# A change to a kernel

A Trainium2 kernel in raw Bass. Each change is traced through the code before it is run; then its result is given, and at the end why.

## The inputs

From the reference program:

~~~python
D_MODEL = 1024
BATCH = 1
SEQ = 128
DEPTH = 2
DEC_BATCH = 1
DEC_SEQ = 256
PAST_LEN = 128
GRID_W = 64
N_EVEN = (DEPTH + 1) // 2
N_ODD = DEPTH // 2
EPS = 1e-6
GN_EPS = 64e-5
ROPE_BASE = 10000.0
Q_BLOCK = 128
H_A = 4
DK_A = 64
DV_A = 128
ALPHA_RANK = 16
GATE_NORM = 16.0
CHUNK = 64
H_B = 8
N_B = 64
W_LORA = 64
A_LORA = 64
G_LORA = 128
H_C = 8
Q_RANK = 256
KV_RANK = 128
NOPE_C = 64
ROPE_C = 32
DV_C = 64
H_D = 4
DH_D = 64
DV_D = 128
N_EXPERTS = 16
N_GROUPS = 4
EXPERTS_PER_GROUP = N_EXPERTS // N_GROUPS
TOP_K = 2
D_FF_EXPERT = 512
MIX_WIDTH = H_A * DV_A + H_B * N_B
EVEN_SPLITS = (H_A * DK_A, H_A * DK_A, H_A * DV_A, H_A * DV_A, 2 * ALPHA_RANK,
               H_B * N_B, H_B * N_B, H_B * N_B, 2 * W_LORA, 2 * A_LORA, G_LORA)
ODD_SPLITS = (Q_RANK, KV_RANK, ROPE_C, H_D * 2 * DH_D, H_D * 2 * DH_D, H_D * DV_D)
EVEN_COLS = sum(EVEN_SPLITS)
ODD_COLS = sum(ODD_SPLITS)
kernel_name = 'hybrid_diffusion_prefix_trunk_step'
~~~

The reference program's inputs, by name, type and shape:

~~~text
x_prompt: float32 [1, 128, 1024]
x_sample: float32 [1, 256, 1024]
state_gla: float32 [1, 1, 2, 4, 64, 128]
state_rwkv: float32 [1, 1, 2, 8, 64, 64]
cache_mla_ckv: float32 [1, 1, 128, 128]
cache_mla_krope: float32 [1, 1, 128, 32]
cache_diff_k: float32 [1, 1, 4, 2, 128, 64]
cache_diff_v: float32 [1, 1, 4, 128, 128]
c: float32 [1, 1024]
c_ctx: float32 [1024]
norm_g: float32 [2, 2, 1024]
w_mod: float32 [2, 1024, 6144]
b_mod: float32 [2, 6144]
ev_w_in: float32 [1, 1024, 3488]
gla_a_up: float32 [1, 2, 16, 256]
gla_a_b: float32 [1, 2, 256]
gla_o_g: float32 [1, 128]
rw_w0: float32 [1, 2, 512]
rw_w2: float32 [1, 2, 64, 512]
rw_a0: float32 [1, 2, 512]
rw_a2: float32 [1, 2, 64, 512]
rw_g2: float32 [1, 128, 512]
rw_kk: float32 [1, 512]
rw_ka: float32 [1, 512]
rw_rk: float32 [1, 8, 64]
rw_gn_g: float32 [1, 512]
rw_gn_b: float32 [1, 512]
ev_w_out: float32 [1, 1024, 1024]
od_w_in: float32 [1, 1024, 1952]
mla_qa_g: float32 [1, 256]
mla_q_up: float32 [1, 256, 768]
mla_kva_g: float32 [1, 128]
mla_kv_up: float32 [1, 128, 1024]
mla_qn_g: float32 [1, 96]
mla_kn_g: float32 [1, 96]
diff_qn_g: float32 [1, 64]
diff_kn_g: float32 [1, 64]
diff_lam: float32 [1, 4, 64]
diff_subln_g: float32 [1, 128]
od_w_out: float32 [1, 1024, 1024]
moe_w_router: float32 [1024, 16]
moe_b_router: float32 [16]
moe_w_gate: float32 [2, 16, 1024, 512]
moe_w_up: float32 [2, 16, 1024, 512]
moe_w_down: float32 [2, 16, 512, 1024]
~~~

## The kernel

This version passes the check below. Parts that the changes do not touch are left out, as marked.

~~~python
import math
from contextlib import ExitStack
# ... lines 3 to 8 stand in the diff
P = 128
D = 1024
KD = D // P
TILES = 3
NTOK = TILES * P
# ... lines 14 to 16 left out
NE = 16
FF = 512
KF = FF // P
SLOTS = 3
CHUNK = KD * 512
EQ, EK_, EV, EG, EAL, ER, EKB, EVB, EWL, EAA, EGL, EVEN = 0, 256, 512, 1024, 1536, 1568, 2080, 2592, 3104, 3232, 3360, 3488
# ... lines 23 to 27 left out
_at = 0
for _n, _w in [("ident", 128), ("lt", 128), ("le", 128), ("gt", 128), ("ge", 128), ("half", 2),
               ("lvl0", 768), ("lvl1", 768), ("sel", 256), ("bdg", 256), ("bdr", 128), ("tie", 16),
               ("cosc", 64), ("sinc", 64), ("cosd", 128), ("sind", 128), ("one", 1)]:
# ... lines 32 to 37 stand in the diff
for _n, _w in [("gla_a_b", 512), ("rw_w0", 1024), ("rw_a0", 1024), ("rw_kk", 512), ("rw_ka", 512), ("rw_rk", 512)]:
    _R[_n] = (_at, _w)
    _at += _w
NROW_E = _at
_at = 0
for _n, _w in [("rw_gn_g", 512), ("rw_gn_b", 512), ("gla_o_g", 128)]:
# ... lines 44 to 46 left out
_at = 0
for _n, _w in [("mla_qa_g", 256), ("mla_kva_g", 128), ("mla_qn_g", 96), ("mla_kn_g", 96), ("diff_qn_g", 64),
               ("diff_kn_g", 64), ("diff_lam", 256), ("diff_subln_g", 128)]:
# ... lines 50 to 52 left out
def bc(ap, axis, n):
    a = ap.unsqueeze(axis)
    shape = list(a.shape)
    shape[axis] = n
    return a.broadcast_to(shape)
def build(nc, io, known):
    seen = {}
    count = {"pe": 0, "act": 0, "dve": 0, "pool": 0}
    with ExitStack() as ctx:
        def sb(name, cols, rows=P):
            return ctx.enter_context(nc.sbuf_tensor(name, [rows, cols], F32))
        sems = {}
        def sem(name):
            if name not in sems:
                sems[name] = ctx.enter_context(nc.semaphore(name))
            return sems[name]
        for e in count:
            sem(e)
        def tick(engine, *name):
            count[engine] += 1
            if name:
                seen[name] = (engine, count[engine])
            return sem(engine), 1
        def when(*name):
            engine, value = known.get(name, ("pe", 1)) if known is not None else ("pe", 1)
            if known and name not in known:
                raise KeyError(name)
            return sem(engine), value
        def end(engine, stage):
            seen[("end", engine, stage)] = (engine, count[engine])
        def meet(eng, me, stage, others=("pe", "act", "dve")):
            for e in others:
                if e != me:
                    s, value = when("end", e, stage)
                    if value > 0:
                        eng.wait_ge(s, value)
        PB = ctx.enter_context(nc.psum_tensor("PB", [P, 8, 512], F32))
# ... lines 90 to 93 left out
        ring = sb("ring", SLOTS * CHUNK)
        gate = sb("gate", 2 * 2 * D)
        modT = sb("modT", 96)
        mulA = sb("mulA", 2 * KD * 2)
        scT = sb("scT", 16)
# ... lines 99 to 105 stand in the diff
            s, w = _C[name]
            return cst[:, s + lo:s + (w if n is None else lo + n)]
        xv = x[:, :].rearrange("p (t d) -> p t d", t=TILES)
        hTv = hT[:, :].rearrange("p (k n) -> p k n", k=KD)
        slot = [ring[:, s * CHUNK:(s + 1) * CHUNK].rearrange("p (k n) -> p k n", k=KD) for s in range(SLOTS)]
        slot_dn = [ring[:, s * CHUNK:(s + 1) * CHUNK].rearrange("p (k n) -> p k n", k=KF) for s in range(SLOTS)]
        gatev = gate[:, :].rearrange("p (c s d) -> p c s d", c=2, s=2)
# ... lines 113 to 115 left out
        def carve(at):
            pos = [at]
            def take(words):
                a = pos[0]
                pos[0] += words
                assert pos[0] <= arena_words, pos[0]
                return arena[:, a:a + words]
            return take
        take = carve(0)
        E = take(2 * EVEN).rearrange("p (t n) -> p t n", t=2)
        rowsE = take(NROW_E)
        oG = take(2 * 512).rearrange("p (t n) -> p t n", t=2)
# ... lines 128 to 143 left out
        aup = take(512)
        w2 = take(512)
# ... lines 146 to 151 stand in the diff
        rowb = xn[0:2, :]
        take = carve(0)
# ... lines 154 to 169 left out
        qup = u0.rearrange("p (k n) -> p k n", k=2)
        prob = take(2 * 384).rearrange("p (b n) -> p b n", b=2)
# ... lines 172 to 181 stand in the diff
        stream = [("mod", (0, n), ("modp", 0, n)) for n in range(12)]
        stream += [("mix", MIX_EIN + n, ("ein", 0, n)) for n in range(7)]
        stream += [("mix", MIX_EIN + n, ("ein", 1, n)) for n in range(7)]
        stream += [("mix", MIX_EOUT + n, ("outp", 0, n)) for n in range(2)]
        first = len(stream)
# ... lines 187 to 212 stand in the diff
            owner = [None] * SLOTS
            def load(kind, src, name):
                s = where[name]
                if owner[s] is not None:
                    sp.wait_ge(*when(*owner[s]))
# ... lines 218 to 243 stand in the diff
        @block.gpsimd
        def _(pool):
            def dma(dst, src, name):
                pool.dma_start(dst, src).then_inc(sem(name), 16)
# ... lines 248 to 279 left out
            pool.wait_ge(sem("st_gla"), 8 * 16)
            pool.wait_ge(sem("st_rwkv"), 16 * 16)
# ... lines 282 to 284 left out
            for d in range(2):
                for h in range(4):
                    r = 64 * (h % 2)
                    dma(SG[r:r + 64, d, h // 2, 128 * (h % 2):128 * (h % 2) + 128], io["state_gla"][d, h], "ld_sg")
                for h in range(8):
# ... lines 290 to 295 stand in the diff
                    dma(gatev[:, c, s, :], io["b_gate"][1, s].partition_broadcast(P), "ld_bgate")
# ... lines 297 to 310 left out
            for h in range(4):
# ... lines 312 to 317 stand in the diff
            pool.wait_ge(sem("st_y"), TILES * 16)
        @block.tensor
        def _(pe):
            reader = [None] * 8
            def claim(b, *name):
                if reader[b] is not None:
                    pe.wait_ge(*when(*reader[b]))
                reader[b] = name
            def mm(out, lhsT, rhs, start=True, stop=True, **k):
                return nc.tensor.matmul(out, lhsT, rhs, start=start, stop=stop, **k)
            def tp(out, in_, n=P):
                return nc.tensor.transpose(out, in_, ident[0:n, 0:n])
            def chunk_landed(*name):
                pe.wait_ge(w_land[where[name]], landed[name])
                return slot[where[name]]
            def mods(l):
                def post(n):
                    pe.wait_ge(*when("modrow", l, n))
                    row = rowb[0:2, 512 * (n % 2):512 * (n % 2) + 512]
                    if n // 2 in (2, 5):
                        for c in range(2):
                            claim(2 + c, "gadd", l, n, c)
                            mm(PB[:, 2 + c, :], C("sel", 128 * c, 128)[0:2, :], row).then_inc(*tick("pe", "gb", l, n, c))
# ... lines 341 to 382 left out
            def gla(g, i, d):
# ... lines 384 to 387 left out
                mm(PB[:, 0, 0:256], loT[0:32, i, 3, :], aup[0:32, 256 * d:256 * d + 256]).then_inc(*tick("pe", "za", *u))
# ... lines 389 to 447 left out
            def rwkv_half(g, i, d, hf):
# ... lines 449 to 498 left out
                for n, c in enumerate((0, 1) if d == 0 else (1, 0)):
                    r = CH * c
                    if n:
                        pe.wait_ge(*when("S", *u, 0))
# ... lines 503 to 538 left out
            def states_T(name, src, wait):
                pe.wait_ge(*when(*wait)) if isinstance(wait, tuple) else pe.wait_ge(sem(wait), 16 * 16)
# ... lines 541 to 545 left out
            def even_out(g, i, t):
                pe.wait_ge(sem("ld_late"), 32 * (g + 1))
                claim(5, "omix", g, i)
                mm(PB[:, 5, :], loT[:, i, 2, :], g2w).then_inc(*tick("pe", "gm", g, i))
# ... lines 550 to 557 left out
            def router(l):
                pe.wait_ge(sem("ld_router"), 32)
# ... lines 560 to 563 left out
                for t in range(TILES):
                    for k in range(KD):
# ... lines 566 to 599 stand in the diff
                    claim(0, "cqT", t)
# ... lines 601 to 604 left out
                pe.wait_ge(sem("ld_odd"), 17 * 16)
                claim(1, "cqT", 3)
                tp(PB[:, 1, 0:128], cckv).then_inc(*tick("pe", "cT", 3))
# ... lines 608 to 641 left out
            def attend():
# ... lines 643 to 656 left out
                def scores(u):
                    q, kk, vs, n = operands(u)
                    claim(u % 2, "prob", u)
                    mm(PB[:, u % 2, 0:128 * n], q, kk).then_inc(*tick("pe", "sc", u))
# ... lines 661 to 738 left out
        def _(act):
            def step(ins, *name):
                ins.then_inc(*tick("act", *name))
                act.wait_ge(sem("act"), count["act"])
            def fn(out, in_, f, *name, **k):
                step(nc.scalar.activation(out, in_, f, **k), *name)
# ... lines 745 to 811 left out
            def even_out(g, i):
                act.wait_ge(*when("end", "dve", f"units{g}"))
# ... lines 814 to 827 stand in the diff
            for g, tiles in enumerate(((0,), (1, 2))):
# ... lines 829 to 843 left out
            for l in range(2):
                if l == 1:
# ... lines 846 to 861 left out
                    for u in range(48):
# ... lines 863 to 865 left out
                        if u >= 2:
                            act.wait_ge(*when("pT", u - 2))
                            act.wait_ge(*when("ov", u - 2))
# ... lines 869 to 873 left out
                end("act", f"mixer{l}")
# ... lines 875 to 881 stand in the diff
        def _(dve):
            V = nc.vector
            def step(ins, *name):
                ins.then_inc(*tick("dve", *name))
                dve.wait_ge(sem("dve"), count["dve"])
            def tt(out, a, b, op, *name):
                step(V.tensor_tensor(out, a, b, op), *name)
            def ts(out, a, s1, s2, op0, op1, *name):
                step(V.tensor_scalar(out, a, s1, s2, op0, op1) if op1 is not None else
                     V.tensor_scalar(out, a, s1, None, op0), *name)
            def stt(out, a, s, b, op0, op1, *name):
                step(V.scalar_tensor_tensor(out=out, in0=a, scalar=s, in1=b, op0=op0, op1=op1), *name)
            def cp(out, a, *name):
                step(V.tensor_copy(out, a), *name)
            def red(out, a, *name, op=ALU.add):
                step(V.tensor_reduce(out, a, AX.X, op), *name)
# ... lines 898 to 902 left out
            def mods(l):
                dve.wait_ge(sem("ld_bgate"), 16 * 4 * (l + 1))
                for n in range(12):
                    kind, half = n // 2, n % 2
# ... lines 907 to 943 left out
            def h8(ap, h=8):
                return ap.rearrange("p (h n) -> p h n", h=h)
# ... lines 946 to 1047 left out
            def even_out(g, i):
                dve.wait_ge(sem("ld_late"), 32 * (g + 1))
# ... lines 1050 to 1075 left out
            def residual(l):
                bank = 0
                for n in range(2):
                    for t in range(TILES):
# ... lines 1080 to 1082 left out
                        tt(tmp, PB[:, bank % 4, :], gv, ALU.mult, "outp", l, "evac", n, t)
                        xs = xv[:, t, 512 * n:512 * n + 512]
# ... lines 1085 to 1149 stand in the diff
                cos = bc(C("cos" + kind, w * (t - 1), w), 1, nh)
                sin = C("sin" + kind, w * (t - 1), w).rearrange("p (a b q) -> p a b q", a=2, b=2)
# ... lines 1152 to 1164 left out
            def odd_prepare():
                dve.wait_ge(sem("ld_odd"), 17 * 16)
# ... lines 1167 to 1238 left out
            def attend():
# ... lines 1240 to 1251 left out
                def out(u):
                    t, m = u // 16, u % 16
                    dve.wait_ge(*when("pv", u))
                    rec = small[:, 68:69]
# ... lines 1256 to 1266 left out
                for u in range(48):
# ... lines 1268 to 1272 left out
                    if u % 16 == 15:
# ... lines 1274 to 1276 left out
                        head_norm(od, h8(hd[:, 0:512], 4), 4, 128, R(rowsO, "diff_subln_g"), "dd", t)
                        ts(od, od, 1.0 - LAM_INIT, None, ALU.mult, None, "omix1", t)
# ... lines 1279 to 1286 stand in the diff
                if g == 1:
# ... lines 1288 to 1293 stand in the diff
                    step(V.memset(RH, 0.0))
                    step(V.memset(UU, 0.0))
                else:
                    dve.wait_ge(sem("ld_sg"), 8 * 16)
# ... lines 1298 to 1344 left out
def constants():
    import numpy as np
    a, b = np.arange(P)[:, None], np.arange(P)[None, :]
    same = (a // CH) == (b // CH)
    c = np.zeros((P, NCONST), np.float32)
    def put(name, v):
        s, w = _C[name]
        c[:, s:s + w] = v
    put("ident", a == b)
    put("lt", same & (a < b))
    put("le", same & (a <= b))
    put("gt", same & (a > b))
    put("ge", same & (a >= b))
    put("half", np.arange(P)[:, None] // CH == np.arange(2)[None, :])
    lv = np.concatenate([(a >> (v + 1) == b >> (v + 1)) & ((a >> v) % 2 == 0) & ((b >> v) % 2 == 1) for v in range(6)], 1)
    lv_t = np.concatenate([(a >> (v + 1) == b >> (v + 1)) & ((a >> v) % 2 == 1) & ((b >> v) % 2 == 0) for v in range(6)], 1)
    put("lvl0", lv)
    put("lvl1", lv_t)
    sel = np.zeros((P, 256))
    sel[0, 0:128] = 1
    sel[1, 128:256] = 1
    put("sel", sel)
    put("bdg", (a // 64) == (np.arange(256)[None, :] // 128))
# ... lines 1368 to 1373 stand in the diff
        tok = np.arange(256)
        ang_r = (tok // 64).astype(np.float32)[:, None] * inv
        ang_c = (tok % 64).astype(np.float32)[:, None] * inv
        ang = np.concatenate([ang_r, ang_r, ang_c, ang_c], -1).astype(np.float32)
        q = dim // 4
# ... lines 1379 to 1385 stand in the diff
        n = -(-w.shape[1] // 512) * 512
        w = np.concatenate([w, np.zeros((w.shape[0], n - w.shape[1]), w.dtype)], 1) if n != w.shape[1] else w
        return w.reshape(KD, P, n // 512, 512).transpose(2, 1, 0, 3).reshape(n // 512, P, CHUNK)
# ... lines 1389 to 1395 stand in the diff
    a["b_gate"] = np.stack([i["b_mod"][:, 2 * D:3 * D], i["b_mod"][:, 5 * D:6 * D]], 1)
# ... lines 1397 to 1423 left out
    io = {n: nc.dram_tensor(f"in_{n}", s, F32, kind="ExternalInput").ap() for n, s in shapes.items()}
    for n, s in _OUTS.items():
        io[n] = nc.dram_tensor(f"out_{n}", s, F32, kind="ExternalOutput").ap()
# ... lines 1427 to 1442 left out
~~~

## The check

Each version is built for the chip and then run in the instruction-level simulator with its race detector on. The run must end, and the outputs must be finite and agree with the reference within bounds. A version can fail by a data race, a semaphore race, a deadlock, NaN or inf, wrong values, a read of memory that it has not written, or a refusal by the build. The simulator fills memory that was never written with NaN and refuses most reads of bytes that still belong to an earlier tile.

## Change 1, to the kernel above

~~~diff
--- before.py
+++ after.py
@@ -3,6 +3,7 @@
 import concourse.bass as bass
 from concourse import mybir
 F32 = mybir.dt.float32
+I32 = mybir.dt.int32
 ALU = mybir.AluOpType
 ACT = mybir.ActivationFunctionType
 AX = mybir.AxisListType
@@ -32,6 +33,15 @@
     _C[_n] = (_at, _w)
     _at += _w
 NCONST = _at
+_M = {}
+_at = 0
+for _n, _w in [("earlier", 128), ("ones", 128), ("tri16", 256), ("row0", 16), ("extra", 80)]:
+    _M[_n] = (_at, _w)
+    _at += _w
+NMOE = _at
+CAP = P
+NX = (2 * NTOK - NE) // P
+ROWS = (NE + NX) * P
 COL_C, COL_NG, COL_BM, NCOL = 0, 16, 48, 144
 _R = {}
 _at = 0
@@ -99,7 +109,11 @@
         small = sb("small", 256)
         brout = sb("brout", 16)
         wrout = sb("wrout", KD * NE)
-        gates = sb("gates", TILES * NE)
+        gatek = sb("gatek", 2 * TILES)
+        rows_i = ctx.enter_context(nc.sbuf_tensor("rows_i", [P, 2 * TILES], I32))
+        xtab = ctx.enter_context(nc.sbuf_tensor("xtab", [P, 8], I32))
+        Xd = nc.dram_tensor("dispatched", (ROWS, D), F32, kind="Internal").ap()
+        Yd = nc.dram_tensor("expert_out", (ROWS, D), F32, kind="Internal").ap()
         arena_words = 26448
         arena = sb("arena", arena_words)
         def C(name, lo=0, n=None):
@@ -146,6 +160,7 @@
         a2 = take(512)
         rowsG = tokm.rearrange("p a n -> p (a n)")[:, 0:NROW_G]
         g2w = tokm[:, 3, :]
+        zeros = oG.rearrange("p t n -> p (t n)")
         tmpE = X4.rearrange("p h n -> p (h n)"), XT4.rearrange("p h n -> p (h n)"), T14.rearrange("p h n -> p (h n)")
         stg = G4
         xn = tokm.rearrange("p a n -> p (a n)")[:, 0:1024]
@@ -172,10 +187,24 @@
         probT = take(2 * 384).rearrange("p (b k n) -> p b k n", b=2, k=3)
         mix = u0[:, 0:1024]
         take = carve(0)
-        hid = take(2 * KF * NTOK).rearrange("p (b j n) -> p b j n", b=2, j=KF)
-        sil = take(4 * NTOK).rearrange("p (b n) -> p b n", b=4)
-        acc = take(TILES * D).rearrange("p (t d) -> p t d", t=TILES)
-        gcur = take(TILES)
+        slots_x = take(3 * CHUNK)
+        xb = take(2 * D).rearrange("p (b d) -> p b d", b=2)
+        xT = take(2 * D).rearrange("p (b n) -> p b n", b=2)
+        sil = take(2 * FF).rearrange("p (b n) -> p b n", b=2)
+        hid = take(2 * FF).rearrange("p (b n) -> p b n", b=2)
+        hidT = take(2 * FF).rearrange("p (b n) -> p b n", b=2)
+        yb = take(2 * D).rearrange("p (b d) -> p b d", b=2)
+        cmoe = take(NMOE)
+        route_w = take(1920)
+        mask = small[:, 176:224]
+        yg = slots_x[:, 0:6 * D].rearrange("p (c d) -> p c d", c=6)
+        assert 2 * D + 2 * FF == TILES * D
+        htok = arena[:, 3 * CHUNK + 2 * D:3 * CHUNK + 2 * D + TILES * D].rearrange("p (t d) -> p t d", t=TILES)
+        wslot = [[ring[:, m * CHUNK:(m + 1) * CHUNK] for m in range(3)],
+                 [slots_x[:, m * CHUNK:(m + 1) * CHUNK] for m in range(3)]]
+        def M(name):
+            a, w = _M[name]
+            return cmoe[:, a:a + w]
         def R(rows, name, lo=0, n=None):
             s, w = _R[name]
             return rows[:, s + lo:s + (w if n is None else lo + n)]
@@ -187,26 +216,42 @@
         stream += [("mod", (1, n), ("modp", 1, n)) for n in range(12)]
         stream += [("mix", MIX_OIN + n, ("oin", n)) for n in range(4)]
         stream += [("mix", MIX_OOUT + n, ("outp", 1, n)) for n in range(2)]
-        where, landed, before = {}, {}, []
-        cnt, pos = [0] * SLOTS, 0
+        where, landed = {}, {}
+        cnt = [0] * SLOTS
         for i, (kind, src, name) in enumerate(stream):
-            if i == first:
-                pos = 0
-                cnt = [c + NE for c in cnt]
-            s = pos % SLOTS
-            pos += 1
+            s = (i if i < first else i - first) % SLOTS
             cnt[s] += 1
             where[name], landed[name] = s, 16 * cnt[s]
-        base = [0, 0]
-        per = [sum(1 for n in stream[:first] if where[n[2]] == s) for s in range(SLOTS)]
-        per1 = [sum(1 for n in stream[first:] if where[n[2]] == s) for s in range(SLOTS)]
-        moe_base = [[16 * c for c in per], [16 * (a + NE + b) for a, b in zip(per, per1)]]
         w_land = [sem(f"w_landed{s}") for s in range(SLOTS)]
-        gu_done, silu_done, hid_done, dn_done, acc_done = (sem(n) for n in (
-            "gate_up_done", "silu_done", "hidden_done", "down_done", "acc_done"))
-        NJ = KF
-        ND = TILES * 2
-        CREDIT = 4
+        EARLY = 2
+        def steps(tag):
+            return {n: sem(f"{tag}_{n}") for n in (
+                "xT_p", "xT_a", "xT_v", "gu", "silu", "hid", "hT_p", "hT_v", "dn", "y_a", "y_v")}
+        def loop(S, base, stride, land, land_base, rows, stores):
+            return dict(S=S, base=base, k=stride, land=land, land_base=land_base, rows=rows, stores=stores)
+        def steps_of(L, step, i, c):
+            v = L["base"] + c + 1 + EARLY
+            return L["S"][step], (v if i is None else i * L["k"] + v)
+        def loads_of(L, sems, base, i, c):
+            v = base + 16 * (c // L["k"] + 1)
+            return sems, (v if i is None else i * 16 + v)
+        half = NE // 2
+        per = [sum(1 for n in stream[:first] if where[n[2]] == m) for m in range(SLOTS)]
+        per1 = [sum(1 for n in stream[first:] if where[n[2]] == m) for m in range(SLOTS)]
+        for n in stream[first:]:
+            landed[n[2]] += 16 * half
+        w_land1 = [sem(f"w_landed{m + 3}") for m in range(3)]
+        blk = steps("blk")
+        x_land = [sem(f"x_landed{b}") for b in range(2)]
+        y_st = [sem(f"y_stored{b}") for b in range(2)]
+        base_loop, extra_loop = [], []
+        for l in range(2):
+            ring_base = [16 * (per[m] + l * (half + per1[m])) for m in range(SLOTS)]
+            base_loop.append(loop(blk, l * NE, 2, [w_land, w_land1], [ring_base, [16 * half * l] * 3],
+                                  (x_land, 16 * half * l), (y_st, 16 * half * l + 16)))
+            ext = [sem(f"ext{l}_w_landed{m}") for m in range(3)]
+            extra_loop.append(loop(steps(f"ext{l}"), 0, 1, [ext], [[0] * 3],
+                                   ([sem(f"ext{l}_x_landed")], 0), ([sem(f"ext{l}_y_stored")], 16)))
         block = ctx.enter_context(nc.Block())
         @block.sync
         def _(sp):
@@ -218,26 +263,40 @@
                 owner[s] = name
                 dram = io["w_mod"][src[0], src[1]] if kind == "mod" else io["w_mix"][src]
                 sp.dma_start(ring[:, s * CHUNK:(s + 1) * CHUNK], dram).then_inc(w_land[s], 16)
-            def experts(layer):
-                for s in range(SLOTS):
-                    if owner[s] is not None:
-                        sp.wait_ge(*when(*owner[s]))
-                    owner[s] = None
-                with sp.Fori(0, NE) as i:
-                    sp.wait_ge(gu_done, i * NJ + layer * NE * NJ)
-                    for m in range(2):
-                        sp.dma_start(ring[:, m * CHUNK:(m + 1) * CHUNK],
-                                     io["w_moe"][layer][m][bass.ds(i, 1)].rearrange("e p n -> (e p) n"))\
-                            .then_inc(w_land[m], 16)
-                    sp.wait_ge(dn_done, i * ND + layer * NE * ND)
-                    sp.dma_start(ring[:, 2 * CHUNK:3 * CHUNK],
-                                 io["w_moe"][layer][2][bass.ds(i, 1)].rearrange("e p n -> (e p) n"))\
-                        .then_inc(w_land[2], 16)
+            def weights(L, l, i, c, b, e):
+                for m in range(3):
+                    sp.wait_ge(*steps_of(L, "gu" if m < 2 else "dn", i, c - L["k"]))
+                    sp.dma_start(wslot[b][m], io["w_moe"][l][m][bass.ds(e, 1)].rearrange("e p n -> (e p) n"))\
+                        .then_inc(L["land"][b][m], 16)
+            def experts(l):
+                L = base_loop[l]
+                for m in range(SLOTS):
+                    if owner[m] is not None:
+                        sp.wait_ge(*when(*owner[m]))
+                    owner[m] = None
+                weights(L, l, None, 0, 0, 0)
+                meet(sp, "sp", f"mixer{l}")
+                if l:
+                    sp.wait_ge(sem("st_cache"), 14 * 16)
+                weights(L, l, None, 1, 1, 1)
+                with sp.Fori(1, half) as i:
+                    for b in range(2):
+                        weights(L, l, i, b, b, i * 2 + b)
+                sp.wait_ge(*when("rows", l))
+                n_extra = nc.sync.value_load(xtab[0:1, 7:8], min_val=0, max_val=NX)
+                with sp.If(n_extra > 0):
+                    X = extra_loop[l]
+                    sp.wait_ge(*steps_of(L, "gu", None, NE - 1))
+                    sp.wait_ge(*steps_of(L, "dn", None, NE - 1))
+                    with sp.Fori(0, NX) as i:
+                        e = nc.sync.value_load(xtab[0:1, bass.ds(i, 1)], min_val=0, max_val=NE - 1)
+                        weights(X, l, i, 0, 0, e)
+                        sp.wait_ge(*steps_of(X, "xT_p", i, -1))
+                        sp.dma_start(xb[:, 0, :], Xd[bass.ds(i * P + NE * P, P), :]).then_inc(X["rows"][0][0], 16)
+                sp.wait_ge(*when("y_all", l))
             for item in stream[:first]:
                 load(*item)
             experts(0)
-            sp.wait_ge(gu_done, NE * NJ)
-            sp.wait_ge(dn_done, NE * ND)
             for item in stream[first:]:
                 load(*item)
             experts(1)
@@ -290,6 +349,31 @@
                     r = 64 * (h % 2)
                     dma(stg[r:r + 64, d, (h // 2) * 128 + r:(h // 2) * 128 + r + 64], io["state_rwkv"][d, h], "ld_sr")
             late_rows(1)
+            def experts(l):
+                meet(pool, "pool", f"mixer{l}")
+                dma(cmoe, io["consts_moe"], "ld_cmoe")
+                pool.wait_ge(sem("xd_zero"), 32)
+                pool.wait_ge(*when("rows", l))
+                for t in range(TILES):
+                    pool.wait_ge(*when("htok", l, t))
+                    for ch in range(2):
+                        pool.indirect_dma_start(
+                            Xd, bass.IndirectOffsetOnAxis(ap=rows_i[:, 3 * ch + t:3 * ch + t + 1], axis=0),
+                            htok[:, t, :], None).then_inc(sem("dispatched"), 16)
+                pool.wait_ge(sem("dispatched"), 96 * (l + 1))
+                L = base_loop[l]
+                with pool.Fori(0, half) as i:
+                    for b in range(2):
+                        pool.wait_ge(*steps_of(L, "xT_p", i, b - 2))
+                        pool.dma_start(xb[:, b, :], Xd[bass.ds(i * 2 * P + b * P, P), :]).then_inc(x_land[b], 16)
+                pool.wait_ge(*when("y_all", l))
+                for t in range(TILES):
+                    for ch in range(2):
+                        pool.indirect_dma_start(
+                            yg[:, 3 * ch + t, :], None, Yd,
+                            bass.IndirectOffsetOnAxis(ap=rows_i[:, 3 * ch + t:3 * ch + t + 1], axis=0))\
+                            .then_inc(sem(f"combined{t}"), 16)
+            experts(0)
             meet(pool, "pool", "moe0")
             for c in range(2):
                 for s in range(2):
@@ -312,6 +396,7 @@
                 dma(io["new_dv"][h], O[:, 0, OVD + 128 * h:OVD + 128 * h + 128], "st_cache")
             pool.wait_ge(sem("st_cache"), 14 * 16)
             nc.gpsimd.memset(small[:, 255:256], 0.0).then_inc(*tick("pool", "caches_stored"))
+            experts(1)
             for t in range(TILES):
                 pool.wait_ge(*when("x_moe", 1, t))
                 dma(io["y"][t], xv[:, t, :], "st_y")
@@ -566,34 +651,90 @@
                         ins = mm(PB[:, 0, 16 * t:16 * t + 16], hTv[:, k, t * P:(t + 1) * P],
                                  wrout[:, 16 * k:16 * k + 16], k == 0, k == KD - 1)
                 ins.then_inc(*tick("pe", "rt", l))
+                for t in range(TILES):
+                    for b in range(2):
+                        claim(2 + (2 * t + b) % 4, "htok_c", l, t, b)
+                        for k in range(4):
+                            ins = tp(PB[:, 2 + (2 * t + b) % 4, 128 * k:128 * k + 128],
+                                     hTv[:, 4 * b + k, t * P:(t + 1) * P])
+                        ins.then_inc(*tick("pe", "htok_p", l, t, b))
+                pe.wait_ge(*when("mask", l))
+                claim(1, "place", l)
+                pe.wait_ge(sem("ld_cmoe"), 16 * (l + 1))
+                for t in range(TILES + 1):
+                    for q in range(t):
+                        ins = mm(PB[:, 1, 16 * t:16 * t + 16], M("ones"), mask[:, 16 * q:16 * q + 16], q == 0,
+                                 t == TILES and q == t - 1)
+                    if t < TILES:
+                        mm(PB[:, 1, 16 * t:16 * t + 16], M("earlier"), mask[:, 16 * t:16 * t + 16], t == 0, True)
+                ins.then_inc(*tick("pe", "places", l))
+            def rows_T(L, i, c, b):
+                pe.wait_ge(*loads_of(L, L["rows"][0][b], L["rows"][1], i, c))
+                pe.wait_ge(*steps_of(L, "xT_v", i, c - 1))
+                pe.wait_ge(*steps_of(L, "xT_a", i, c - 1))
+                pe.wait_ge(*steps_of(L, "hT_v", i, c - L["k"]))
+                for k in range(KD):
+                    ins = tp(PB[:, k // 4, 128 * (k % 4):128 * (k % 4) + 128], xb[:, b, 128 * k:128 * k + 128])
+                ins.then_inc(L["S"]["xT_p"], 1)
+            def gate_up(L, i, c, b):
+                pe.wait_ge(*steps_of(L, "xT_a", i, c))
+                pe.wait_ge(*steps_of(L, "xT_v", i, c))
+                pe.wait_ge(*steps_of(L, "silu", i, c - L["k"]))
+                pe.wait_ge(*steps_of(L, "hid", i, c - L["k"]))
+                for m in range(2):
+                    pe.wait_ge(*loads_of(L, L["land"][b][m], L["land_base"][b][m], i, c))
+                    w = wslot[b][m].rearrange("p (k n) -> p k n", k=KD)
+                    for k in range(KD):
+                        ins = mm(PB[:, 2 + 2 * m + b, :], xT[:, b, 128 * k:128 * k + 128], w[:, k, :], k == 0, k == KD - 1)
+                ins.then_inc(L["S"]["gu"], 1)
+            def hidden_T(L, i, c, b, ahead):
+                pe.wait_ge(*steps_of(L, "hid", i, c))
+                pe.wait_ge(*steps_of(L, "xT_a", i, c + ahead))
+                for k in range(KF):
+                    ins = tp(PB[:, 0, 128 * k:128 * k + 128], hid[:, b, 128 * k:128 * k + 128])
+                ins.then_inc(L["S"]["hT_p"], 1)
+            def down(L, i, c, b):
+                pe.wait_ge(*steps_of(L, "hT_v", i, c))
+                pe.wait_ge(*steps_of(L, "y_a", i, c - 1))
+                pe.wait_ge(*steps_of(L, "y_v", i, c - 1))
+                pe.wait_ge(*loads_of(L, L["land"][b][2], L["land_base"][b][2], i, c))
+                w = wslot[b][2].rearrange("p (k n) -> p k n", k=KF)
+                for h in range(2):
+                    for k in range(KF):
+                        ins = mm(PB[:, 6 + h, :], hidT[:, b, 128 * k:128 * k + 128], w[:, k, 512 * h:512 * h + 512],
+                                 k == 0, k == KF - 1)
+                ins.then_inc(L["S"]["dn"], 1)
             def experts(l):
                 for b in range(8):
                     if reader[b] is not None:
                         pe.wait_ge(*when(*reader[b]))
                     reader[b] = None
-                pe.wait_ge(*when("gates", l))
-                B = l * NE
-                with pe.Fori(0, NE) as i:
-                    pe.wait_ge(w_land[0], i * 16 + (moe_base[l][0] + 16))
-                    pe.wait_ge(w_land[1], i * 16 + (moe_base[l][1] + 16))
-                    for j in range(KF):
-                        pe.wait_ge(hid_done, i * NJ + (B * NJ + j + CREDIT - 1))
-                        for m in range(2):
-                            for k in range(KD):
-                                ins = mm(PB[:, 2 * m + j % 2, 0:NTOK], slot[m][:, k, 128 * j:128 * j + 128],
-                                         hTv[:, k, :], k == 0, k == KD - 1)
-                        ins.then_inc(gu_done, 1)
-                    pe.wait_ge(w_land[2], i * 16 + (moe_base[l][2] + 16))
-                    pe.wait_ge(hid_done, i * NJ + (B * NJ + NJ + CREDIT))
-                    for n in range(ND):
-                        t, c = n // 2, n % 2
-                        pe.wait_ge(acc_done, i * ND + (B * ND + n + 1))
-                        for j in range(KF):
-                            ins = mm(PB[:, 4 + n % 2, :], hid[:, 0, j, t * P:(t + 1) * P],
-                                     slot_dn[2][:, j, 512 * c:512 * c + 512], j == 0, j == KF - 1)
-                        ins.then_inc(dn_done, 1)
-                pe.wait_ge(acc_done, (B + NE) * ND + 2)
-                pe.wait_ge(hid_done, (B + NE) * NJ + CREDIT)
+                L = base_loop[l]
+                rows_T(L, None, 0, 0)
+                gate_up(L, None, 0, 0)
+                rows_T(L, None, 1, 1)
+                hidden_T(L, None, 0, 0, 1)
+                gate_up(L, None, 1, 1)
+                with pe.Fori(0, half - 1) as i:
+                    for n in (1, 2):
+                        rows_T(L, i, n + 1, (n + 1) % 2)
+                        down(L, i, n - 1, (n - 1) % 2)
+                        hidden_T(L, i, n, n % 2, 1)
+                        gate_up(L, i, n + 1, (n + 1) % 2)
+                down(L, None, NE - 2, 0)
+                hidden_T(L, None, NE - 1, 1, 0)
+                down(L, None, NE - 1, 1)
+                n_extra = nc.tensor.value_load(xtab[0:1, 7:8], min_val=0, max_val=NX)
+                with pe.If(n_extra > 0):
+                    X = extra_loop[l]
+                    for step in ("hT_v", "y_a", "y_v"):
+                        pe.wait_ge(*steps_of(L, step, None, NE - 1))
+                    with pe.Fori(0, NX) as i:
+                        rows_T(X, i, 0, 0)
+                        gate_up(X, i, 0, 0)
+                        hidden_T(X, i, 0, 0, 0)
+                        down(X, i, 0, 0)
+                pe.wait_ge(*when("y_all", l))
             def odd_keys_queries():
                 for t in range(TILES):
                     pe.wait_ge(*when("ocn", t))
@@ -814,14 +955,51 @@
                 fn(E[:, i, EG:EG + 512], E[:, i, EG:EG + 512], ACT.Silu, "siluG", g, i)
                 root("og", g, i)
                 root("oy", g, i)
+            def rows_copy(L, i, c, b):
+                act.wait_ge(*steps_of(L, "xT_p", i, c))
+                act.wait_ge(*steps_of(L, "gu", i, c - L["k"]))
+                nc.scalar.activation(xT[:, b, 0:512], PB[:, 0, :], ACT.Copy).then_inc(L["S"]["xT_a"], 1)
+            def silu(L, i, c, b):
+                act.wait_ge(*steps_of(L, "gu", i, c))
+                act.wait_ge(*steps_of(L, "hid", i, c - L["k"]))
+                nc.scalar.activation(sil[:, b, :], PB[:, 2 + b, :], ACT.Silu).then_inc(L["S"]["silu"], 1)
+            def store(L, i, c, b, row):
+                act.wait_ge(*steps_of(L, "dn", i, c))
+                act.wait_ge(*loads_of(L, L["stores"][0][b], L["stores"][1], i, c - L["k"]))
+                nc.scalar.activation(yb[:, b, 0:512], PB[:, 6, :], ACT.Copy).then_inc(L["S"]["y_a"], 1)
+                act.wait_ge(*steps_of(L, "y_a", i, c))
+                act.wait_ge(*steps_of(L, "y_v", i, c))
+                act.dma_start(Yd[row, :], yb[:, b, :]).then_inc(L["stores"][0][b], 16)
             def experts(l):
-                B = l * NE
-                with act.Fori(0, NE) as i:
-                    for j in range(KF):
-                        act.wait_ge(gu_done, i * NJ + (B * NJ + j + 1))
-                        act.wait_ge(hid_done, i * NJ + (B * NJ + j + CREDIT - 3))
-                        nc.scalar.activation(sil[:, j, :], PB[:, j % 2, 0:NTOK], ACT.Silu).then_inc(silu_done, 1)
+                L = base_loop[l]
+                rows_copy(L, None, 0, 0)
+                silu(L, None, 0, 0)
+                rows_copy(L, None, 1, 1)
+                silu(L, None, 1, 1)
+                with act.Fori(0, half - 1) as i:
+                    for n in (1, 2):
+                        rows_copy(L, i, n + 1, (n + 1) % 2)
+                        store(L, i, n - 1, (n - 1) % 2, bass.ds(i * 2 * P + (n - 1) * P, P))
+                        silu(L, i, n + 1, (n + 1) % 2)
+                for n in (NE - 2, NE - 1):
+                    store(L, None, n, n % 2, slice(n * P, (n + 1) * P))
+                n_extra = nc.scalar.value_load(xtab[0:1, 7:8], min_val=0, max_val=NX)
+                with act.If(n_extra > 0):
+                    X = extra_loop[l]
+                    for b in range(2):
+                        act.wait_ge(*loads_of(L, y_st[b], L["stores"][1], None, NE - 2 + b))
+                    with act.Fori(0, NX) as i:
+                        rows_copy(X, i, 0, 0)
+                        silu(X, i, 0, 0)
+                        store(X, i, 0, 0, bass.ds(i * P + NE * P, P))
+                    act.wait_ge(*loads_of(X, X["stores"][0][0], X["stores"][1], None, NX - 1))
+                for b in range(2):
+                    act.wait_ge(*loads_of(L, y_st[b], L["stores"][1], None, NE - 2 + b))
+                fn(small[:, 254:255], small[:, 75:76], ACT.Copy, "y_all", l)
             act.wait_ge(sem("ld_const"), 32)
+            act.wait_ge(*when("zeros"))
+            act.dma_start(Xd.rearrange("(b p) d -> p b d", p=P), bc(zeros, 1, NE + NX)).then_inc(sem("xd_zero"), 16)
+            act.dma_start(Yd[NE * P:ROWS, :].rearrange("(b p) d -> p b d", p=P), bc(zeros, 1, NX)).then_inc(sem("xd_zero"), 16)
             fn(scT[:, :], cols[:, COL_C:COL_C + 16], ACT.Silu, "scT")
             mods(0)
             norm(0, 0)
@@ -875,7 +1053,13 @@
                 norm(l, 1)
                 act.wait_ge(*when("rt", l))
                 fn(small[:, 128:176], PB[:, 0, 0:48], ACT.Sigmoid, "scores", l)
-                act.wait_ge(*when("gates", l))
+                for t in range(TILES):
+                    for b in range(2):
+                        act.wait_ge(*when("htok_p", l, t, b))
+                        fn(htok[:, t, 512 * b:512 * b + 512], PB[:, 2 + (2 * t + b) % 4, :], ACT.Copy,
+                           "htok_c", l, t, b)
+                    seen[("htok", l, t)] = ("act", count["act"])
+                act.wait_ge(*when("rows", l))
                 experts(l)
                 end("act", f"moe{l}")
         @block.vector
@@ -1085,65 +1269,125 @@
                         tt(xs, xs, tmp, ALU.add)
                         bank += 1
             def route(l):
+                at = [0]
+                def w(n):
+                    at[0] += n
+                    return route_w[:, at[0] - n:at[0]]
+                sel, c2, gsc, grank, big = w(48), w(192), w(12), w(48), w(768)
+                rank, f0, f1, gw, row, ge = w(48), w(48), w(48), w(48), w(48), w(48)
+                cum, xbk, off, ov, rec = w(16), w(16), w(16), w(16), w(4)
+                c1 = big[:, 0:192]
+                v4 = lambda a: a.rearrange("p (g e) -> p g e", e=4)
+                v44 = lambda a: a.rearrange("p (g e j) -> p g e j", e=4, j=4)
+                v16 = lambda a: a.rearrange("p (t e) -> p t e", e=16)
+                s = small[:, 128:176]
+                tie = bc(C("tie").rearrange("p (e j) -> p e j", e=4), 1, 12)
                 dve.wait_ge(sem("ld_router"), 32)
                 dve.wait_ge(*when("scores", l))
-                s, sel, rank, keep = (arena[:, 64 * n:64 * n + 16] for n in range(4))
-                gsc, grank = arena[:, 256:260], arena[:, 264:268]
-                c1, c2 = arena[:, 320:384], arena[:, 384:448]
-                tie = C("tie")
-                tie44 = tie.rearrange("p (e j) -> p e j", e=4)
+                tt(v16(sel), v16(s), bc(brout[:, :], 1, TILES), ALU.add)
+                tt(v44(c1), bc(v4(sel), 2, 4), bc(v4(sel), 3, 4), ALU.is_gt)
+                tt(v44(c2), bc(v4(sel), 2, 4), bc(v4(sel), 3, 4), ALU.is_equal)
+                tt(v44(c2), v44(c2), tie, ALU.mult)
+                tt(c1, c1, c2, ALU.add)
+                red(rank, c1.rearrange("p (g j) -> p g j", j=4))
+                ts(mask, rank, 1.5, None, ALU.is_lt, None)
+                tt(sel, sel, mask, ALU.mult)
+                red(gsc, v4(sel))
+                tt(v44(c1[:, 0:48]), bc(v4(gsc), 2, 4), bc(v4(gsc), 3, 4), ALU.is_gt)
+                tt(v44(c2[:, 0:48]), bc(v4(gsc), 2, 4), bc(v4(gsc), 3, 4), ALU.is_equal)
+                tt(v44(c2[:, 0:48]), v44(c2[:, 0:48]), tie[:, 0:TILES], ALU.mult)
+                tt(c1[:, 0:48], c1[:, 0:48], c2[:, 0:48], ALU.add)
+                red(grank[:, 0:12], c1[:, 0:48].rearrange("p (g j) -> p g j", j=4))
+                ts(grank[:, 0:12], grank[:, 0:12], 0.5, None, ALU.is_lt, None)
+                tt(v4(mask), v4(mask), bc(grank[:, 0:12], 2, 4), ALU.mult, "mask", l)
+                tt(gw, mask, s, ALU.mult)
+                red(rec[:, 0:TILES], v16(gw))
+                step(V.reciprocal(rec[:, 0:TILES], rec[:, 0:TILES]))
+                tt(v16(gw), v16(gw), bc(rec[:, 0:TILES], 2, 16), ALU.mult)
+                dve.wait_ge(sem("ld_cmoe"), 16 * (l + 1))
+                tri = M("tri16").rearrange("p (e j) -> p e j", e=16)
+                tt(big.rearrange("p (t e j) -> p t e j", t=TILES, e=16), bc(v16(mask), 2, 16), bc(tri, 1, TILES), ALU.mult)
+                red(rank, big.rearrange("p (g j) -> p g j", j=16))
+                ts(f0, rank, 0.5, None, ALU.is_lt, None)
+                tt(f0, f0, mask, ALU.mult)
+                tt(f1, mask, f0, ALU.subtract)
+                dve.wait_ge(*when("places", l))
+                cp(cum, PB[:, 1, 48:64])
+                ts(xbk, cum, CAP + 0.5, None, ALU.is_ge, None)
+                ts(ov, cum, 2 * CAP + 0.5, None, ALU.is_ge, None)
+                tt(xbk, xbk, ov, ALU.add)
+                tt(big[:, 0:256].rearrange("p (e j) -> p e j", e=16), bc(xbk, 1, 16), tri, ALU.mult)
+                red(off, big[:, 0:256].rearrange("p (e j) -> p e j", e=16))
+                tt(cum, off, xbk, ALU.add)
+                ts(ov, off, float(CAP), float((NE - 1) * P), ALU.mult, ALU.add)
+                tt(ov, ov, M("row0"), ALU.subtract)
+                ts(ge, PB[:, 1, 0:48], CAP - 0.5, None, ALU.is_ge, None)
+                tt(v16(row), PB[:, 1, 0:48].rearrange("p (t e) -> p t e", e=16), bc(M("row0"), 1, TILES), ALU.add,
+                   "place", l)
+                tt(v16(ge), v16(ge), bc(ov, 1, TILES), ALU.mult)
+                tt(row, row, ge, ALU.add)
+                for ch, f in enumerate((f0, f1)):
+                    tt(c2[:, 0:48], f, gw, ALU.mult)
+                    red(gatek[:, 3 * ch:3 * ch + 3], v16(c2[:, 0:48]))
+                    tt(f, f, row, ALU.mult)
+                    red(rec[:, 0:3], v16(f))
+                    cp(rows_i[:, 3 * ch:3 * ch + 3], rec[:, 0:3])
+                tt(big[:, 0:80].rearrange("p (b e) -> p b e", e=16), bc(cum, 1, NX),
+                   M("extra").rearrange("p (b e) -> p b e", e=16), ALU.is_le)
+                red(off[:, 0:NX], big[:, 0:80].rearrange("p (b e) -> p b e", e=16))
+                ts(off[:, 0:NX], off[:, 0:NX], float(NE - 1), None, ALU.min, None)
+                cp(off[:, 7:8], cum[:, 15:16])
+                step(V.memset(off[:, NX:7], 0.0))
+                cp(xtab[:, :], off[:, 0:8], "rows", l)
+            def rows_copy(L, i, c, b):
+                dve.wait_ge(*steps_of(L, "xT_p", i, c))
+                dve.wait_ge(*steps_of(L, "gu", i, c - L["k"]))
+                V.tensor_copy(xT[:, b, 512:1024], PB[:, 1, :]).then_inc(L["S"]["xT_v"], 1)
+            def hidden(L, i, c, b):
+                dve.wait_ge(*steps_of(L, "silu", i, c))
+                dve.wait_ge(*steps_of(L, "hT_p", i, c - L["k"]))
+                V.tensor_tensor(hid[:, b, :], sil[:, b, :], PB[:, 4 + b, :], ALU.mult).then_inc(L["S"]["hid"], 1)
+            def hidden_copy(L, i, c, b):
+                dve.wait_ge(*steps_of(L, "hT_p", i, c))
+                dve.wait_ge(*steps_of(L, "dn", i, c - L["k"]))
+                V.tensor_copy(hidT[:, b, :], PB[:, 0, :]).then_inc(L["S"]["hT_v"], 1)
+            def out_copy(L, i, c, b):
+                dve.wait_ge(*steps_of(L, "dn", i, c))
+                dve.wait_ge(*loads_of(L, L["stores"][0][b], L["stores"][1], i, c - L["k"]))
+                V.tensor_copy(yb[:, b, 512:1024], PB[:, 7, :]).then_inc(L["S"]["y_v"], 1)
+            def experts(l):
+                L = base_loop[l]
+                rows_copy(L, None, 0, 0)
+                hidden(L, None, 0, 0)
+                rows_copy(L, None, 1, 1)
+                hidden_copy(L, None, 0, 0)
+                hidden(L, None, 1, 1)
+                with dve.Fori(0, half - 1) as i:
+                    for n in (1, 2):
+                        rows_copy(L, i, n + 1, (n + 1) % 2)
+                        out_copy(L, i, n - 1, (n - 1) % 2)
+                        hidden_copy(L, i, n, n % 2)
+                        hidden(L, i, n + 1, (n + 1) % 2)
+                out_copy(L, None, NE - 2, 0)
+                hidden_copy(L, None, NE - 1, 1)
+                out_copy(L, None, NE - 1, 1)
+                n_extra = nc.vector.value_load(xtab[0:1, 7:8], min_val=0, max_val=NX)
+                with dve.If(n_extra > 0):
+                    X = extra_loop[l]
+                    for b in range(2):
+                        dve.wait_ge(*loads_of(L, y_st[b], L["stores"][1], None, NE - 2 + b))
+                    with dve.Fori(0, NX) as i:
+                        rows_copy(X, i, 0, 0)
+                        hidden(X, i, 0, 0)
+                        hidden_copy(X, i, 0, 0)
+                        out_copy(X, i, 0, 0)
                 for t in range(TILES):
-                    s = small[:, 128 + 16 * t:144 + 16 * t]
-                    tt(sel, s, brout[:, :], ALU.add)
-                    for gi in range(4):
-                        a = sel[:, 4 * gi:4 * gi + 4]
-                        o1 = c1[:, 16 * gi:16 * gi + 16].rearrange("p (e j) -> p e j", e=4)
-                        o2 = c2[:, 16 * gi:16 * gi + 16].rearrange("p (e j) -> p e j", e=4)
-                        tt(o1, bc(a, 1, 4), bc(a, 2, 4), ALU.is_gt)
-                        tt(o2, bc(a, 1, 4), bc(a, 2, 4), ALU.is_equal)
-                        tt(o2, o2, tie44, ALU.mult)
-                        tt(o1, o1, o2, ALU.add)
-                    red(rank, c1.rearrange("p (e j) -> p e j", j=4))
-                    ts(keep, rank, 1.5, None, ALU.is_lt, None)
-                    tt(c1[:, 0:16], sel, keep, ALU.mult)
-                    red(gsc, c1[:, 0:16].rearrange("p (g e) -> p g e", g=4))
-                    o1 = c1[:, 0:16].rearrange("p (e j) -> p e j", e=4)
-                    o2 = c2[:, 0:16].rearrange("p (e j) -> p e j", e=4)
-                    tt(o1, bc(gsc, 1, 4), bc(gsc, 2, 4), ALU.is_gt)
-                    tt(o2, bc(gsc, 1, 4), bc(gsc, 2, 4), ALU.is_equal)
-                    tt(o2, o2, tie44, ALU.mult)
-                    tt(o1, o1, o2, ALU.add)
-                    red(grank, o1)
-                    ts(grank, grank, 0.5, None, ALU.is_lt, None)
-                    tt(h8(keep, 4), h8(keep, 4), bc(grank, 2, 4), ALU.mult)
-                    tt(keep, keep, s, ALU.mult)
-                    red(small[:, 0:1], keep)
-                    step(V.reciprocal(small[:, 0:1], small[:, 0:1]))
-                    ts(gates[:, 16 * t:16 * t + 16], keep, small[:, 0:1], None, ALU.mult, None)
-                step(V.memset(acc, 0.0))
-                cp(small[:, 2:3], small[:, 0:1], "gates", l)
-            def experts(l):
-                B = l * NE
-                with dve.Fori(0, NE) as i:
-                    V.tensor_copy(gcur, gates[:, bass.ds(i, TILES, step=NE)]).then_inc(sem("gcur"), 1)
-                    for j in range(KF):
-                        dve.wait_ge(silu_done, i * NJ + (B * NJ + j + 1))
-                        if j == 0:
-                            dve.wait_ge(dn_done, i * ND + B * ND)
-                        V.tensor_tensor(hid[:, 0, j, :], sil[:, j, :], PB[:, 2 + j % 2, 0:NTOK], ALU.mult)\
-                            .then_inc(hid_done, 1)
-                    dve.wait_ge(sem("gcur"), i + (B + 1))
-                    for n in range(ND):
-                        t, c = n // 2, n % 2
-                        dve.wait_ge(dn_done, i * ND + (B * ND + n + 1))
-                        a = acc[:, t, 512 * c:512 * c + 512]
-                        V.scalar_tensor_tensor(out=a, in0=PB[:, 4 + n % 2, :], scalar=gcur[:, t:t + 1], in1=a,
-                                               op0=ALU.mult, op1=ALU.add).then_inc(acc_done, 1)
-                    dve.wait_ge(acc_done, i * ND + (B * ND + ND + 2))
-                dve.wait_ge(acc_done, (B + NE) * ND + 2)
-                for t in range(TILES):
-                    tt(acc[:, t, :], acc[:, t, :], gatev[:, 0 if t == 0 else 1, 1, :], ALU.mult)
-                    tt(xv[:, t, :], xv[:, t, :], acc[:, t, :], ALU.add, "x_moe", l, t)
+                    dve.wait_ge(sem(f"combined{t}"), 32 * (l + 1))
+                    y0, y1 = yg[:, t, :], yg[:, 3 + t, :]
+                    ts(y0, y0, gatek[:, t:t + 1], None, ALU.mult, None)
+                    stt(y0, y1, gatek[:, 3 + t:4 + t], y0, ALU.mult, ALU.add)
+                    tt(y0, y0, gatev[:, 0 if t == 0 else 1, 1, :], ALU.mult)
+                    tt(xv[:, t, :], xv[:, t, :], y0, ALU.add, "x_moe", l, t)
             def rope(v, t, kind, nh, tmp):
                 w = 32 if kind == "c" else 64
                 q = w // 4
@@ -1279,8 +1523,12 @@
                         mixed(1, t)
             dve.wait_ge(sem("ld_const"), 32)
             dve.wait_ge(sem("ld_x"), 16 * TILES)
-            V.memset(small[:, 70:71], 0.0).then_inc(hid_done, CREDIT)
-            V.memset(small[:, 71:72], 0.0).then_inc(acc_done, 2)
+            step(V.memset(zeros, 0.0), "zeros")
+            step(V.memset(small[:, 70:80], 0.0))
+            ahead = [(S[name], EARLY) for S in [blk] + [X["S"] for X in extra_loop] for name in S]
+            ahead += [(n, 16) for n in y_st + [X["stores"][0][0] for X in extra_loop]]
+            for n, (which, value) in enumerate(ahead):
+                V.memset(small[:, 80 + n:81 + n], 0.0).then_inc(which, value)
             mods(0)
             norm(0, 0)
             for g, tiles in enumerate(((0,), (1, 2))):
@@ -1288,6 +1536,7 @@
                     pass
                 copies(("ein", g), tiles, 7, EVEN, E)
                 if g == 0:
+                    dve.wait_ge(sem("xd_zero"), 32)
                     dve.wait_ge(sem("ld_even"), 16 * 5)
                     dve.wait_ge(*when("SG0"))
                     dve.wait_ge(*when("SR0"))
@@ -1368,6 +1617,11 @@
     put("bdr", (a // 64) == (b // 64))
     put("tie", np.tile((np.arange(4)[None, :] < np.arange(4)[:, None]).reshape(1, 16), (P, 1)))
     put("one", 1.0)
+    m = np.zeros((P, NMOE), np.float32)
+    for name, v in (("earlier", a < b), ("ones", 1.0), ("row0", np.arange(NE) * P), ("extra", np.arange(80) // 16),
+                    ("tri16", (np.arange(16)[None, :] < np.arange(16)[:, None]).reshape(1, 256))):
+        s, w = _M[name]
+        m[:, s:s + w] = v
     for kind, dim in (("c", 32), ("d", 64)):
         half = dim // 2
         inv = (1.0 / (np.float32(10000.0) ** (np.arange(0, half, 2, dtype=np.float32) / np.float32(half)))).astype(np.float32)
@@ -1379,7 +1633,7 @@
         sign = np.concatenate([-np.ones(q), np.ones(q), -np.ones(q), np.ones(q)])
         put("cos" + kind, np.cos(ang).reshape(2, P, dim).transpose(1, 0, 2).reshape(P, 2 * dim))
         put("sin" + kind, (np.sin(ang) * sign).reshape(2, P, dim).transpose(1, 0, 2).reshape(P, 2 * dim))
-    return c
+    return c, m
 def layout(i):
     import numpy as np
     def blocks(w):
@@ -1389,7 +1643,7 @@
     def column(v):
         return v.reshape(-1, P).T
     a = {}
-    a["consts"] = constants()
+    a["consts"], a["consts_moe"] = constants()
     a["x"] = np.concatenate([i["x_prompt"].reshape(1, P, D), i["x_sample"].reshape(2, P, D)], 0)
     cc = np.stack([column(i["c_ctx"]), column(i["c"][0])], 2).reshape(P, 16)
     a["cols"] = np.concatenate([cc, column(i["norm_g"].reshape(-1)), column(i["b_mod"].reshape(-1))], 1)
~~~

### Trace

1. Hunks in order.
- Header: adds `I32`, the table `_M` (NMOE = 128+128+256+16+80 = 608), `NX = (768-16)//128 = 5` and `ROWS = 21*128`.
- Buffers: `gates` goes. `gatek`, `rows_i` and `xtab` (int32) and the DRAM tensors `Xd` and `Yd` come. `zeros` aliases `oG`. The expert arena is recarved.
- Semaphores: the stream counters, eleven `blk` semaphores plus two `ext` sets, `x_land` and `y_st`.
- SP: weight streaming with an `If` for extra blocks.
- Pool: constants load, scatter, row loads, gather.
- PE: token-major transposes in banks 2 to 5, places in bank 1, the block loop.
- ACT: zero fills, copies, silu, stores, `y_all`.
- DVE: new `route`, the block loop, combine, seeds.
- Host: `consts_moe`.

2. Space. 3*4096 = 12288, xb to 14336, xT to 16384, sil 17408, hid 18432, hidT 19456, yb 21504, cmoe 22112, route_w 24032. This is under 26448. Inside `route_w` the takes are 48+192+12+48+768+288+64+4 = 1424, under 1920. `htok` spans 14336 to 17408, exactly xT plus sil.

3. Does `htok` get overwritten while the scatter reads it? Pool waits `dispatched` at 96(l+1), the full count of six DMAs, before loading xb. ACT and DVE write xT only after `xT_p`, and PE raises that after `x_land`. The chain holds.

4. Routing arithmetic. `v44` compares sel[j] > sel[i] and reduces over j, with tie j < i; rank < 1.5 keeps two per group. `gsc` has 12 entries, and `tie[:,0:TILES]` matches [P,3,4,4]. Masking by the best group leaves two ones per token, and `f0`/`f1` split them by `tri16`.

5. Places. For t=1: `ones` on q=0 with start, then `earlier` with start False. For t=3, q=0..2 gives totals in columns 48:64. The groups run one after another in bank 1, so a later clear of the bits harms no open group. Place 128 of expert e gives 128e+128+(128*off+1920-128e) = 2048+128*off, the first row of its extra block. Extra blocks sum to at most (768-number of active experts)/128, hence at most 5. `extra` with `is_le` counts experts whose inclusive sum is at most b, which is the owner of block b. The clamp at 15 covers unused blocks.

6. Is `xtab` fully written? Columns 0:5 come from the reduction, 5:7 from the memset, 7 from `cum[:,15:16]`. `cp(xtab[:, :], off[:, 0:8], "rows", l)` writes all eight. SP and ACT wait `rows`; PE reaches its load behind `x_land`, which Pool issued after `rows`; DVE waited on its own tick.

7. Seeds. `steps_of` gives base+c+3. For layer 0, c=-2 waits 1 and c=-1 waits 2, under a seed of 2. Layer 1 has base 16 and the count stands at 18, so c=-2 waits 17. Extra sets use k=1: c=-1 waits i+2, met at i=0 by the seed.

8. Weight semaphores. The first part has 28 items, so per = 10, 9, 9. Each slot then gets eight expert loads per layer. `landed[n[2]] += 16 * half` and `ring_base` = 16*(per + l*(8+per1)) agree. For c=3, `loads_of` adds 32+16i, the second load of slot 1 at i=0. Reloads wait `gu` or `dn` of c-2, so two loads on one semaphore are not mixed.

9. PE loop, first trip. rows_T(2) waits hT_v(0), xT_a(1), xT_v(1); down(0) waits hT_v(0); hidden_T(1) waits hid(1) and xT_a(2); gate_up(2) waits silu(0), hid(0). ACT does rows_copy(2) before store(0), and DVE rows_copy(2) before out_copy(0), so no cycle. A middle trip i=3 handles blocks 7 and 8 with the same offsets. Last trip i=6 reaches gate_up(15) and hidden_T(14). The tail does down(14), hidden_T(15), down(15).

10. Bank 0 carries both row and hidden transposes. hidden_T(n) follows rows_T(n+1) and waits ACT's `xT_a`; rows_T(n+1) waits DVE's hT_v(n-1). At the tail, down(14) has waited hT_v(14) before hidden_T(15). Bank 1 is closed by `xT_v`; banks 6 and 7 by `y_a`, `y_v`.

11. Can a store race with the next copy into yb? Both writers wait `y_st` for c-2. The seed is 16 and stores base is 16+128l; block 14 and 15 waits are 144 in layer 0, exactly seed plus eight stores. The Trainium skill's DMA page advises that a DMA semaphore be 0 at first DMA use, and here DVE puts in 16 first. The counting itself stays exact, and the first store's wait requires that seed, so the two increments are ordered. Whether a checker objects is not shown.

12. Extra path. SP waits base gu(15) and dn(15) before writing ring and xb[0]; PE waits hT_v, y_a, y_v of block 15. ACT and DVE wait both `y_st`. All five iterations run, on `Xd` rows that `xd_zero` filled, so no NaN enters. `Yd` rows gathered are always written ones.

13. `y_all` follows both `y_st` totals and, in the branch, the last extra store. The gather fills `yg` inside slots_x after all PE reads there. DVE waits `combined{t}` at 32(l+1), both gathers. SP, PE and Pool all wait `y_all`.

14. `zeros`: DVE ticks the memset, ACT waits it before both fills, and DVE waits `xd_zero` at 32 before the even units reuse `oG`. The removed `gu_done`/`dn_done` waits of SP are covered by `y_all`.

15. New early writes: SP fills arena 0 to 12288 and Pool fills 21504 to 22112 once `mixer{l}` ends, while `norm(l,1)` may still use `xn` in `tokm`. The carve lines for `tokm` and the norm body are left out. `oG` ends at 12096, so whether they overlap cannot be shown. Whether ACT's `htok` writes in layer 1 need `caches_stored` likewise cannot be shown. No printed line makes either a fault.

16. Engine legality: `hid` reads one PSUM operand, Pool touches only SBUF and DRAM, ACT and DVE write fp32 to SBUF, and the indices are int32.

17. Weighing. No printed line yields a failure. The riskiest accesses are the arena loads beside the second norm, and the reuse of `htok` as xT, which `pool.wait_ge(sem("dispatched"), 96 * (l + 1))` closes. The forecast is a pass, with a data race over arena scratch as the main remaining risk.

Verdict before the run: it passes the check (chance of passing: 72 in 100).

### Result

The version passed the check.

## Why change 1 passed

A near version failed with a data race:

~~~text
RaceCondition: Single-core race (core 0)
WRITE(arena) without proper synchronization with prior op READ(arena) that updates st_cache to 16, but this WRITE only waited on st_cache >= 0. Both are SDMA packets (numbered per (queue, engine) ring, over the whole run, in the order their producers registered them): prior is packets on SWDGE queue 0 (qPoolDynamic) engines 0,1,2,3,4,5,6,7,8,9,10,11,12,13,14,15 (#118 on engine 0); current is packets on HWDGE queue of SP (qSPDynamicHW) engines 0,1,2,3,4,5,6,7,8,9,10,11,12,13,14,15 (#97 on engine 0): different DMA queues, and nothing but a waited semaphore orders packets across queues. Remedy: w [cut]
[cut]
~~~

From that version to this one:

~~~diff
--- before.py
+++ after.py
@@ -277,4 +277,6 @@
                 weights(L, l, None, 0, 0, 0)
                 meet(sp, "sp", f"mixer{l}")
+                if l:
+                    sp.wait_ge(sem("st_cache"), 14 * 16)
                 weights(L, l, None, 1, 1, 1)
                 with sp.Fori(1, half) as i:
~~~

The place where the near version breaks is SP's prefetch of expert 1 in layer 1. `weights(L, l, None, 1, 1, 1)` writes `wslot[1]`, which is `slots_x`, arena words 0 to 12288. Expert 0 goes to `ring`, outside the arena.

Pool's cache stores, such as `dma(io["new_dv"][h], O[:, 0, OVD + 128 * h:...], "st_cache")`, still read the arena as DMA sources. `meet(sp, "sp", "mixer1")` waits only for `pe`, `act` and `dve`, and none of them has waited for `st_cache` by then, so it says nothing about these stores. The line that orders them is `if l: sp.wait_ge(sem("st_cache"), 14 * 16)`, a wait for 224.

The near version lacks just those two lines. Its message names a READ(arena) that updates `st_cache` to 16 against an SP WRITE(arena) that waited on `st_cache >= 0`, on two DMA queues. That fits the expert 1 loads; likely, since the message names no source line.

The rule, from the message and the Trainium skill's DMA page: a waited completion semaphore orders DMAs on different queues; the queues themselves do not. On a chip the near version could store cache rows already overwritten by weights (not run). In the kernel before the change, SP's expert loads wrote only `ring`.

Pool's own later arena writes follow its own `st_cache` wait.

The trace in hindsight. The forecast was right. Step 15 came nearest: it saw that SP fills arena 0 to 12288 after `mixer{l}`. It set that against `xn` and the norm, though, and did not name Pool's cache stores or the printed `sp.wait_ge(sem("st_cache"), 14 * 16)`. Step 17 closed a different access with the `dispatched` wait, so the real risk was left unexamined.



Steps 7, 8 and 11 recount correctly: first waits 1 and 2, stream shares 10, 9, 9, and a store count of 144 at the end of layer 0. The pass settles, for the checker, step 11's doubt about the seed of 16 and step 15's doubts, which rested on left-out `tokm`, norm and `caches_stored` lines. It proves nothing about the chip there.

To carry over. When a change makes one queue load into memory that used to be scratch, list the DMAs on other queues that still read it, and check for a wait on their full completion count; waits on `pe`, `act` and `dve`, when none of these has waited for those DMAs to complete, itself or through another engine's wait, do not cover them.
